# A change to a kernel

A Trainium2 kernel in Tile. Each change is traced through the code before it is run; then its result is given, and at the end why.

## The inputs

From the reference program:

~~~python
D_MODEL = 1024
BATCH = 1
SEQ = 2048
DEPTH = 1
N_META = 16
EPS = 1e-6
A_HEADS = 4
A_DK = 128
A_DV = 128
A_CONV = 4
A_CHUNK = 64
A_WK = A_HEADS * A_DK
A_WV = A_HEADS * A_DV
B_HEADS = 4
B_DK = 128
B_DV = 128
B_CHUNK = 16
B_WK = B_HEADS * B_DK
B_WV = B_HEADS * B_DV
PROJ_SPLITS = (A_WK, A_WK, A_WV, A_HEADS, A_HEADS, A_WV, B_WK, B_WK, B_WV, B_WV, D_MODEL, D_MODEL)
PROJ_WIDTH = sum(PROJ_SPLITS)
kernel_name = 'hybrid_gdn_hgrn2_gated_merge'
_first_inputs = setup_inputs
_narrow_inputs = setup_inputs
~~~

The reference program's inputs, by name, type and shape:

~~~text
x: float32 [1, 2048, 1024]
meta_tokens: float32 [16, 1024]
norm_w: float32 [1, 1024]
w_in: float32 [1, 1024, 6152]
conv_w: float32 [1, 4, 1536]
a_log: float32 [1, 4]
dt_bias: float32 [1, 4]
gnorm_a: float32 [1, 128]
gnorm_b: float32 [1, 128]
hgrn_lower_bounds: float32 [1, 512]
w_branch_a: float32 [1, 512, 1024]
w_branch_b: float32 [1, 512, 1024]
w_out: float32 [1, 1024, 1024]
final_norm_w: float32 [1024]
~~~

## The kernel

This version passes the check below. Parts that the changes do not touch are left out, as marked.

~~~python
from contextlib import ExitStack
from itertools import chain
import concourse.bass as bass
import concourse.tile as tile
from concourse import mybir
from concourse._compat import with_exitstack
F32 = mybir.dt.float32
F16 = mybir.dt.float16
U8 = mybir.dt.uint8
I32 = mybir.dt.int32
AF = mybir.ActivationFunctionType
ALU = mybir.AluOpType
AX = mybir.AxisListType
P = 128
D = 1024
KT = D // P
H = 4
NM = 16
TAPS = 4
EPS = 1e-6
XS = 1024.0
WS_EXP = 15
MS = 16384.0
TINY = 1e-30
YA, YB = 2.0 ** -20, 2.0 ** -19
OFS = 3000
AHEAD = 400
EARLY = 3
LV = 6
NTB = 1
YB_ = 3
HALF = (2, 6)
MOST = (0, 3, 6)
GATES = ("ga0", "ga1", "gb0", "gb1")
EVEN = (0, 2, 4, 6)
FIRST = (0, 1, 3, 4, 6)
DK = 128.0
OFF_Q, OFF_K, OFF_V, OFF_BA, OFF_Z = 0, 512, 1024, 1536, 1544
OFF_BQ, OFF_BF, OFF_BI, OFF_BG = 2056, 2568, 3080, 3592
OFF_GA, OFF_GB = 4104, 5128
LEVELS = [1, 2, 4, 8, 16, 32, 64]
C16 = {"ident": (0, 128), "gt": (128, 256), "le": (256, 384), "ones": (384, 512), "neg": (512, 1024)}
C32 = {"ident": (0, 128), "ones": (128, 256), "eye16": (256, 272), "nstrict": (272, 288),
       "lowb": (288, 320), "mA": (320, 321), "mB": (321, 322)}
@with_exitstack
def hybrid_kernel(ctx: ExitStack, tc: tile.TileContext, x, meta_tokens, norm_w, w_in, conv_w, a_log,
                  dt_bias, gnorm_a, gnorm_b, w_branch_a, w_branch_b, w_out, final_norm_w,
                  cst, out):
    nc = tc.nc
    V, A, G, T, SY = nc.vector, nc.scalar, nc.gpsimd, nc.tensor, nc.sync
    xf = x[0]
    of = out[0]
    seq = xf.shape[0]
    NCH = seq // P + 1
    NP_ = seq // (2 * P)
    NW = NCH * H
    cp = ctx.enter_context(tc.tile_pool(name="cp", bufs=1))
    wp = ctx.enter_context(tc.tile_pool(name="wp", bufs=6))
    sp = ctx.enter_context(tc.tile_pool(name="sp", bufs=3))
    tp = ctx.enter_context(tc.tile_pool(name="tp", bufs=2))
    xp = ctx.enter_context(tc.tile_pool(name="xp", bufs=2))
    ap = ctx.enter_context(tc.tile_pool(name="ap", bufs=1))
    ps = ctx.enter_context(tc.tile_pool(name="ps", bufs=2, space=bass.MemoryType.PSUM))
    dp = ctx.enter_context(tc.tile_pool(name="dp", bufs=1, space=bass.MemoryType.DRAM))
    k16 = cp.tile([P, 1024], F16, name="k16")
    k32 = cp.tile([P, 322], F32, name="k32")
    SY.dma_start(k32, cst[:, 1024 + 11 * 64:])
    def c16(n):
        a, b = C16[n]
        return k16[:, a:b]
    def c32(n):
        a, b = C32[n]
        return k32[:, a:b]
    A.preload_act_table_set("natural_log_exp_and_others")
    id32 = c32("ident")
    one = c32("ones")[:, 0:1]
    def psd(name="d"):
        return ps.tile([P, 512], F32, tag="d", name=name, bufs=3)
    def pse(name="e"):
        return ps.tile([P, 512], F32, tag="e", name=name, bufs=2)
    def pss(name="s"):
        return ps.tile([P, 512], F32, tag="s", name=name, bufs=2)
    def pso(name="o"):
        return ps.tile([P, 512], F32, tag="o", name=name, bufs=1)
    def raw_t(name, tag="raw"):
        return ap.tile([P, H, TAPS - 1 + 2 * P], F32, tag=tag, name=name, bufs=2 if tag == "raw" else 3)
    def acc_t(name):
        return raw_t(name, "acc").rearrange("p h i -> p (h i)")[:, :D]
    def rsqrt(dst, src, n, tag):
        t = tp.tile([P, n], F32, tag=f"rs{tag}", name=f"rs{tag}")
        V.tensor_scalar(dst.bitcast(I32), src.bitcast(I32), -0.5, float(0x5F3759DF), ALU.mult, ALU.add)
        for _ in range(3):
            V.tensor_tensor(t, dst, dst, ALU.mult)
            V.scalar_tensor_tensor(t, t, -0.5, src, ALU.mult, ALU.mult)
            V.scalar_tensor_tensor(dst, t, 1.5, dst, ALU.add, ALU.mult)
    def rows_to_cols(dst, src, n):
        st = tp.tile([n, P], F32, tag="r2c", name="r2c", bufs=1)
        SY.dma_start(st, src)
        pt = pss("r2cp")
        T.transpose(pt[:, :n], st, id32[:n, :n])
        V.tensor_copy(dst, pt[:, :n])
    nw = cp.tile([P, KT], F32, name="nw")
    rows_to_cols(nw, norm_w.rearrange("o (k p) -> (o k) p", p=P), KT)
    def load_small():
        cw = cp.tile([P, TAPS, 12], F32, name="cw")
        rows_to_cols(cw.rearrange("p j b -> p (j b)"), conv_w[0].rearrange("j (b p) -> (j b) p", p=P), TAPS * 12)
        gna = cp.tile([P, 1], F32, name="gna")
        gnb = cp.tile([P, 1], F32, name="gnb")
        SY.dma_start(gna, gnorm_a.rearrange("o p -> p o"))
        SY.dma_start(gnb, gnorm_b.rearrange("o p -> p o"))
        hv = cp.tile([1, 2, H], F32, name="hv")
        SY.dma_start(hv[:, 0, :], a_log)
        SY.dma_start(hv[:, 1, :], dt_bias)
        hb = cp.tile([P, 2, H], F32, name="hb")
        hbp = pss("hbp")
        T.matmul(hbp[:, :2 * H], c32("ones")[0:1, :], hv.rearrange("o a h -> o (a h)"), start=True, stop=True)
        V.tensor_copy(hb.rearrange("p a h -> p (a h)"), hbp[:, :2 * H])
        return cw, gna, gnb, hb
    def scale_of(stats, nt, tag):
        sc = cp.tile([P, 2], F32, name=f"sc_{tag}")
        s = sc[:, 0:1]
        np_ = psd("np")
        T.matmul(np_[:, 0:nt], c32("ones"), stats[:, :nt], start=True, stop=True)
        V.tensor_reduce(s, np_[:, 0:nt], AX.X, ALU.add)
        V.tensor_scalar(s.bitcast(I32), s.bitcast(I32), -0.5, float(0x5F3759DF + (WS_EXP << 23)), ALU.mult, ALU.add)
        V.tensor_scalar(s.bitcast(I32), s.bitcast(I32), 0x7F800000, None, ALU.bitwise_and)
        V.tensor_scalar(sc[:, 1:2], s, XS, None, ALU.mult)
        V.reciprocal(sc[:, 1:2], sc[:, 1:2])
        return sc
    def load_begin(parts, rows, tag, pool=None):
        w = (pool or wp).tile([P, KT, 2, 512], F16, tag="w", name=f"w_{tag}")
        raw = w.rearrange("p k a n -> p k (a n)").bitcast(F32)
        for (i0, src) in parts:
            SY.dma_start(raw[:, i0:i0 + 4, :], src)
        return w, raw, rows, tag
    def stats_steps(begun, dve=()):
        w, raw, rows, tag = begun
        stats = tp.tile([P, KT], F32, tag="stats", name="stats", bufs=4)
        for k in range(0, KT, 2):
            g = slice(k, k + 2)
            if k in dve:
                V.tensor_reduce(stats[:, g], raw[:, g, :], AX.X, ALU.max, apply_absolute_value=True)
                if rows is not None:
                    V.tensor_tensor(stats[:, g], stats[:, g], rows[:, g], ALU.mult)
                V.tensor_tensor(stats[:, g], stats[:, g], stats[:, g], ALU.mult)
            else:
                for j in (k, k + 1):
                    junk = sp.tile([P, 512], F16, tag="junk", name="junk", bufs=1)
                    sc = rows[:, j:j + 1] if rows is not None else 1.0
                    A.activation(junk, raw[:, j, :], AF.Square, scale=sc, accum_out=stats[:, j:j + 1])
            yield
        return w, raw, rows, tag, stats
    def split_steps(begun, dve=(), scale=None):
        E = scale or V
        w, raw, rows, tag, stats = begun
        sc = scale_of(stats, KT, tag)
        for k in range(KT):
            t = sp.tile([P, 512], F32, tag="st", name="wsc")
            if rows is not None:
                E.tensor_scalar(t, raw[:, k, :], rows[:, k:k + 1], sc[:, 0:1], ALU.mult, ALU.mult)
            else:
                V.tensor_scalar(t, raw[:, k, :], sc[:, 0:1], None, ALU.mult)
            A.activation(w[:, k, 0, :], t, AF.Copy)
            (V if k in dve else G).tensor_tensor(w[:, k, 1, :], t, w[:, k, 0, :], ALU.subtract)
            yield
        return w, sc[:, 1:2], sc[:, 0:1]
    def prepare(begun, dst, dve=((), ())):
        wsl[dst] = yield from split_steps((yield from stats_steps(begun, dve[0])), dve[1],
                                             G if dst in GATES else V)
        if dst in GATES:
            V.tensor_scalar(hu[:, GATES.index(dst):GATES.index(dst) + 1], wsl[dst][1], 0.5, None, ALU.mult)
    def run_steps(steps, n=None):
        for _ in (steps if n is None else range(n)):
            if n is not None and next(steps, steps) is steps:
                return
    def in_begin(off, tag, pool=None):
        ap = w_in[0][:, off:off + 512].rearrange("(k p) n -> p k n", p=P)
        return load_begin([(0, ap[:, 0:4, :]), (4, ap[:, 4:8, :])], nw, tag, pool)
    def br_begin(w, g, tag):
        ap = w[0].rearrange("(k p) n -> p k n", p=P)
        return load_begin([(0, ap[:, :, 0:512]), (4, ap[:, :, 512:1024])], g.broadcast_to([P, KT]), tag)
    def out_begin(i, pool):
        ap = w_out[0][:, i * 512:(i + 1) * 512].rearrange("(k p) n -> p k n", p=P)
        return load_begin([(0, ap[:, 0:4, :]), (4, ap[:, 4:8, :])], None, f"o{i}", pool)
    xs_d = [dp.tile([P, KT, 2, P if i == 0 else 2 * P], F16, name=f"xs_d{i}") for i in range(NP_ + 1)]
    ya_d = [dp.tile([P, H, 2, P], F16, name=f"ya_d{c}") for c in range(NCH)]
    yb_d = [dp.tile([P, H, 2, P], F16, name=f"yb_d{c}") for c in range(NCH)]
    uy = cp.tile([P, 2], F32, name="uy")
    ba = cp.tile([P, NCH, 2 * H], F32, name="ba")
    SPLITS = ((0, 0), (0, 1), (1, 0))
    def tok_major(po, xt, c0, wt, cols=512):
        for j in range(0, 512, cols):
            n = 0
            for k in range(KT):
                for (xa, wa) in SPLITS:
                    T.matmul(po[:, j:j + cols], xt[:, k, xa, c0:c0 + P], wt[:, k, wa, j:j + cols], start=(n == 0),
                             stop=(n == 23))
                    n += 1
    def ch_major(po, xt, c0, ncol, wt, h):
        n = 0
        for k in range(KT):
            for (xa, wa) in SPLITS:
                T.matmul(po, wt[:, k, wa, h * P:(h + 1) * P], xt[:, k, xa, c0:c0 + ncol],
                         start=(n == 0), stop=(n == 23))
                n += 1
    def heads(t):
        return t.rearrange("p (h i) -> p h i", h=H)
    cg = ExitStack()
    gp = cg.enter_context(tc.tile_pool(name="gp", bufs=1))
    wsl, beg = {}, {}
    hist = gp.tile([P, 3, H, TAPS - 1], F32, name="hist")
    G.memset(hist, 0.0)
    hu = cp.tile([P, 4], F32, name="hu")
    def conv(n, xt, pidx, dst, later=False, tag=None):
        nc_ = 1 if pidx == 0 else 2
        ntok = nc_ * P
        b = "qkv".index(n)
        raw = raw_t("raw", tag or ("raw" if n == "k" else "acc"))
        V.tensor_copy(raw[:, :, 0:TAPS - 1], hist[:, b])
        w = wsl[n][0]
        for g in range(2):
            pq = psd("pc")
            for j in range(2):
                if pidx == 0:
                    ch_major(pq[:, j * 256:j * 256 + NM], xt, P - NM, NM, w, 2 * g + j)
                else:
                    ch_major(pq[:, j * 256:(j + 1) * 256], xt, 0, 256, w, 2 * g + j)
            src = pq.rearrange("p (j i) -> p j i", j=2)
            if pidx == 0:
                A.activation(raw[:, 2 * g:2 * g + 2, TAPS - 1 + P - NM:TAPS - 1 + P], src[:, :, :NM], AF.Copy)
            else:
                with tc.high_priority(offset=OFS):
                    A.activation(raw[:, 2 * g:2 * g + 2, TAPS - 1:], src, AF.Copy)
        if pidx == 0:
            G.memset(raw[:, :, 0:TAPS - 1 + P - NM], 0.0)
        V.tensor_copy(hist[:, b], raw[:, :, ntok:ntok + TAPS - 1])
        def rows(h, j):
            return raw[:, h, j:j + ntok].rearrange("p (c i) -> p c i", c=nc_)
        for h in range(H):
            def wv(j):
                return cw[:, j, 4 * b + h:4 * b + h + 1]
            av = dst[:, h, 0:nc_]
            A.activation(av, rows(h, TAPS - 1), AF.Copy, scale=wv(TAPS - 1))
            for j in range(TAPS - 1):
                V.scalar_tensor_tensor(av, rows(h, j), wv(j), av, ALU.mult, ALU.add)
        def silu():
            th = raw[:, :, 0:ntok].rearrange("p h (c i) -> p h c i", c=nc_)
            for h in range(0, H, 2):
                A.activation(th[:, h:h + 2], dst[:, h:h + 2, 0:nc_], AF.Tanh, scale=0.5)
                V.scalar_tensor_tensor(dst[:, h:h + 2, 0:nc_], th[:, h:h + 2], 1.0, dst[:, h:h + 2, 0:nc_], ALU.add, ALU.mult)
        if later:
            return silu
        silu()
    def pair_tile(i):
        t = wp.tile([P, KT, 2, 512], F16, tag="w", name=f"pair{i}")
        t = t.rearrange("p k a n -> p (k a n)").bitcast(F32)
        kq = t[:, 0:2 * D].rearrange("p (h c a i) -> p h c a i", h=H, c=2, a=2)
        v = t[:, 2 * D:3 * D].rearrange("p (h c i) -> p h c i", h=H, c=2)
        lp = t[:, 3 * D:4 * D].rearrange("p (h a i) -> p h a i", h=H, a=2)
        return {"kq": kq, "k": kq[:, :, :, 0, :], "q": kq[:, :, :, 1, :], "v": v, "lp": lp}
    def xpair(p):
        t = xp.tile([P, KT, 2, 2 * P], F16, tag="x", name="x")
        SY.dma_start(t, xs_d[p + 1])
        return t
    def gate_tiles(c):
        if c % 3:
            t = raw_t("mix").rearrange("p h i -> p (h i)")[:, :D], acc_t("tb")
        else:
            t = mp.tile([P, 2, D], F32, tag="xm", name="gx")
            t = t[:, 0], t[:, 1]
        return [x.rearrange("p (a n) -> p a n", a=2) for x in t]
    def gate(c, xt, which, t, parts=(0, 1)):
        c0 = ((c - 1) % 2) * P
        for i in parts:
            n = f"g{which}{i}"
            j = 2 * "ab".index(which) + i
            pg = psd("pgate")
            tok_major(pg, xt, c0, wsl[n][0], 256 if c < 4 else 512)
            A.activation(t[:, i, :], pg, AF.Tanh, scale=hu[:, j:j + 1])
        return t
    bw = gp.tile([P, 2, KT, 2 * H], F16, name="bw")
    bst = gp.tile([P, KT, 2 * H], F32, name="bst")
    def load_ba():
        SY.dma_start(bst, w_in[0][:, OFF_BA:OFF_BA + 2 * H].rearrange("(k p) n -> p k n", p=P))
        stats = tp.tile([P, KT], F32, tag="stats", name="stats", bufs=4)
        sq = sp.tile([P, 512], F32, tag="st", name="sq")
        V.tensor_tensor(bst, bst, nw.unsqueeze(2).broadcast_to([P, KT, 2 * H]), ALU.mult)
        A.activation(sq[:, :KT * 2 * H], bst.rearrange("p k n -> p (k n)"), AF.Square, accum_out=stats[:, 0:1])
        sc = scale_of(stats, 1, "ba")
        A.activation(bw[:, 0], bst, AF.Copy, scale=sc[:, 0:1])
        V.scalar_tensor_tensor(bw[:, 1], bst, sc[:, 0:1], bw[:, 0], ALU.mult, ALU.subtract)
        return sc[:, 1:2]
    with ExitStack() as c1:
        p1 = c1.enter_context(tc.tile_pool(name="p1", bufs=1))
        p2 = c1.enter_context(tc.tile_pool(name="p1b", bufs=2))
        k8 = p1.tile([P, 11 * 64], U8, name="k8")
        Tbs = [p1.tile([P, 4 * 64, 4], F32, name=f"Tb{i}") for i in range(NTB)]
        S = p1.tile([P, H, P], F32, name="S_b")
        PTs = [p1.tile([P, H, P], F32, name=f"PT{i}") for i in range(2)]
        def xload(c):
            h = acc_t("hx")
            if c == 0:
                V.memset(h, 0.0)
                SY.dma_start(h[P - NM:P, :], meta_tokens)
            else:
                SY.dma_start(h, xf[(c - 1) * P:c * P, :])
            return h
        def xprep(h, xt, c0):
            ss = tp.tile([P, 1], F32, tag="ssx", name="ssx")
            junk = xt[:, 0:4, :, c0:c0 + P]
            A.activation(junk, h.rearrange("p (k a i) -> p k a i", k=4, a=2), AF.Square, accum_out=ss)
            ms = tp.tile([P, 1], F32, tag="msx", name="msx")
            V.tensor_scalar(ms, ss, 1.0 / D, EPS, ALU.mult, ALU.add)
            r = tp.tile([P, 1], F32, tag="rx", name="rx")
            rsqrt(r, ms, 1, "x")
            V.tensor_scalar(r, r, XS, None, ALU.mult)
            hs = [xt[:, :, a, c0:c0 + P] for a in range(2)]
            hk = h.rearrange("p (k i) -> p k i", k=KT)
            A.activation(hs[0], hk, AF.Copy, scale=r)
            V.scalar_tensor_tensor(hs[1], hk, r, hs[0], ALU.mult, ALU.subtract)
            for a in range(2):
                pt = ps.tile([P, KT, P], F16, tag="d", name="xT", bufs=3)
                for k in range(KT):
                    T.transpose(pt[:, k, :], hs[a][:, k, :], c16("ident"))
                with tc.high_priority(offset=OFS):
                    if a == 0:
                        A.activation(hs[a], pt, AF.Copy)
                    else:
                        V.tensor_copy(hs[a], pt)
        def ba_proj(c, xt, c0):
            pb = psd("pba")
            n = 0
            for k in range(KT):
                for (xa, wa) in SPLITS:
                    T.matmul(pb[:, :2 * H], xt[:, k, xa, c0:c0 + P], bw[:, wa, k, :], start=(n == 0), stop=(n == 23))
                    n += 1
            V.tensor_copy(ba[:, c, :], pb[:, :2 * H])
        def log1pexp(L, X):
            V.tensor_scalar(L.bitcast(I32), X.bitcast(I32), 0x7FFFFFFF, None, ALU.bitwise_and)
            A.activation(L, L, AF.Exp, scale=-1.0)
            A.activation(L, L, AF.Ln, bias=one)
        def project(xt, n, dst, L, j):
# ... lines 343 to 350 left out
            for g in range(2):
                X = dst[:, 2 * g:2 * g + 2, 0:n, 0:P]
                if n == 1:
                    G.memset(X[:, :, :, 0:P - NM], 0.0)
                    for h in range(2):
                        A.activation(X[:, h, 0, P - NM:], p4[2 * g + h][:, 0:NM], AF.Copy, scale=u)
                else:
                    pq = psd("pq")
                    for h in range(2):
# ... lines 360 to 362 left out
                L = p2.tile([P, 2, 2, P], F32, tag="L", name="L")[:, :, 0:n]
                log1pexp(L, X)
                yield g, X, L
        def query(xt):
            qx = p2.tile([P, H, 2, 3 * P // 2], F32, tag="qx", name="qx")
            for g, X, L in project(xt, 2, qx, "q", "bq"):
                mark["V"] = V.scalar_tensor_tensor(L, X, 0.0, L, ALU.min, ALU.subtract)
                mark["A"] = A.activation(L, L, AF.Exp)
                V.tensor_tensor(X, X, L, ALU.mult)
            return qx
        def front_f(xt, n):
            ff = p1.tile([P, H, 2, P], F32, tag="ff", name="ff")
            kk = raw_t("kk")[:, :, 0:2 * P].rearrange("p h (c i) -> p h c i", c=2)
            for g, X, L in project(xt, n, ff, "f", "bf"):
                kg = kk[:, 2 * g:2 * g + 2, 0:n]
                V.scalar_tensor_tensor(kg, X, 0.0, L, ALU.max, ALU.add)
                A.activation(kg, kg, AF.Exp, scale=-1.0)
                V.scalar_tensor_tensor(X, X, 0.0, L, ALU.min, ALU.subtract)
            return kk, ff
        def front_i(c, xt, c0):
            wi, ui = wsl["bi"][:2]
            v = p2.tile([P, H, P], F32, tag="v", name="v")
            pi = psd("pi")
            tok_major(pi, xt, c0, wi)
            with tc.high_priority(offset=OFS):
                A.activation(v, heads(pi), AF.Copy, scale=ui)
            return v
        def front_g(c, xt, c0):
            wg, ug = wsl["bg"][:2]
            sg = p2.tile([P, H, P], F32, tag="sg", name="sg")
            L = p2.tile([P, H, P], F32, tag="L", name="Lg")
            pg = psd("pg")
            tok_major(pg, xt, c0, wg)
            with tc.high_priority(offset=OFS):
                A.activation(sg, heads(pg), AF.Copy, scale=ug)
            log1pexp(L, sg)
            V.scalar_tensor_tensor(L, sg, 0.0, L, ALU.min, ALU.subtract)
            A.activation(L, L, AF.Exp)
            G.tensor_tensor(sg, sg, L, ALU.mult)
            return sg
        def decays(Tb, f):
            def row(s):
                a = 4 * (64 - P // s)
                return Tb[:, a:a + 4 * (P // (2 * s)) if s < P else a + 4]
            fv = f.rearrange("p h (n z t) -> p h n z t", z=2, t=2)
            V.tensor_tensor(row(2)[:, :, 1:3].rearrange("p (h n) z -> p h n z", h=H), fv[:, :, :, :, 0], fv[:, :, :, :, 1], ALU.add)
            for s in LEVELS[1:]:
                src = row(s)
                if s < 64:
                    sv = src.rearrange("p (n z) t -> p n z t", z=2)
                    a, b = sv[:, :, :, 1], sv[:, :, :, 2]
                else:
                    a, b = (src[:, :, j:j + 1].broadcast_to([P, H, 2]) for j in (1, 2))
                V.tensor_tensor(row(2 * s)[:, :, 1:3], a, b, ALU.add)
# ... lines 417 to 419 left out
        def lv_tile(name):
            return p1.tile([P, H, P], F32, tag="lv", name=name, bufs=LV)
        def blocks(t, s):
            return t.rearrange("p h (n z t) -> p (h n) z t", z=2, t=s)
        def scan1(c, kk, ff, qx, i, v, sg):
# ... lines 425 to 427 left out
            def pairs(t):
                return t.rearrange("p h (n t) -> p h n t", t=2)
            def times(K, s, a):
                n = lv_tile("lv")
                E = G if a == 2 else V
                E.tensor_tensor(blocks(n, s), blocks(K, s),
                                row(s)[:, :, a:a + 2].unsqueeze(3).broadcast_to([P, 2 * H * P // (4 * s), 2, s]), ALU.mult)
                return n
            K = lv_tile("K2")
            G.tensor_tensor(pairs(K)[:, :, :, 0], pairs(k)[:, :, :, 0], pairs(f)[:, :, :, 1], ALU.mult)
            A.activation(pairs(K)[:, :, :, 1], pairs(k)[:, :, :, 1], AF.Copy)
            if c > 0:
                PT = PTs[c % 2]
# ... lines 441 to 443 left out
                Q = lv_tile("Q2")
# ... lines 445 to 451 left out
                        T.matmul(plv[:, j], k[:, 2 * g + j], qx[:, 2 * g + j, i], start=True, stop=True)
                    V.copy_predicated(PT[:, hs], k8[:, 0:P].unsqueeze(1).broadcast_to([P, 2, P]), plv[:, :, 0:P])
                    V.copy_predicated(pairs(PT[:, hs])[:, :, :, 1], k8[:, P:P + 64].unsqueeze(1).broadcast_to([P, 2, 64]),
                                      plv[:, :, P:])
            for l, s in enumerate(LEVELS[1:]):
                if c > 0:
                    if s < 32:
                        pl = pse("pl")
                        for h in range(H):
                            T.matmul(pl[:, h * P:(h + 1) * P], K[:, h], Q[:, h], start=True, stop=True)
                        a = P + 64 + l * P
                        V.copy_predicated(PT, k8[:, a:a + P].unsqueeze(1).broadcast_to([P, H, P]), heads(pl))
                    else:
                        if s == 32:
                            plv = heads(pse("pl"))
                        for h in range(H):
                            for a in range(0, P, 2 * s):
                                T.matmul(plv[a:a + s, h, a + s:a + 2 * s], K[:, h, a:a + s], Q[:, h, a + s:a + 2 * s],
                                         start=True, stop=True)
                        for a in range(0, P, 2 * s):
                            A.activation(PT[a:a + s, :, a + s:a + 2 * s], plv[a:a + s, :, a + s:a + 2 * s], AF.Copy)
                    Q = times(Q, s, 0)
                K = times(K, s, 2)
            pk = pse("pk")
            for h in range(H):
                T.transpose(pk[:, h * P:(h + 1) * P], K[:, h, :], id32)
            kd = p1.tile([P, H, P], F32, tag="kd", name="kd")
            A.activation(kd, heads(pk), AF.Copy)
            if c > 0:
                po = pso("po")
                for h in range(H):
                    T.matmul(po[:, h * P:(h + 1) * P], Q[:, h, :], S[:, h, :], start=True, stop=False)
                    T.matmul(po[:, h * P:(h + 1) * P], PT[:, h, :], v[:, h, :], start=False, stop=True)
            pu = pss("pu")
            for h in range(H):
                T.matmul(pu[:, h * P:(h + 1) * P], kd[:, h, :], v[:, h, :], start=True, stop=True)
            if c == 0:
                V.tensor_copy(S, heads(pu))
                return
            for h in range(H):
                V.scalar_tensor_tensor(S[:, h, :], S[:, h, :], row(P)[:, h, 1:2], pu[:, h * P:(h + 1) * P], ALU.mult, ALU.add)
            ss = tp.tile([P, H], F32, tag="ssb", name="ssb")
            for h in range(H):
                A.activation(kd[:, h, :], po[:, h * P:(h + 1) * P], AF.Square, accum_out=ss[:, h:h + 1])
            V.tensor_scalar(ss, ss, 1.0 / (DK * DK), EPS, ALU.mult, ALU.add)
            r = tp.tile([P, H], F32, tag="rb", name="rb")
            rsqrt(r, ss, H, "b")
            V.tensor_scalar(r, r, uy[:, 1:2], None, ALU.mult)
            finish(c, heads(po), r, sg, sg, yb_d, p1, "o")
        def finish(c, po, r, sg, y, y_d, pool, psx):
            for h in range(H):
                V.scalar_tensor_tensor(y[:, h, :], po[:, h, :], r[:, h:h + 1], sg[:, h, :], ALU.mult, ALU.mult)
            yp = pool.tile([P, 2, H, P], F16, tag="yp", name="yp", bufs=1)
            A.activation(yp[:, 0], y, AF.Copy)
            G.tensor_tensor(yp[:, 1], y, yp[:, 0], ALU.subtract)
            pt = ps.tile([P, H, 2, P], F16, tag=psx, name="yT", bufs=1 if psx == "o" else 2)
            for a in range(2):
                for h in range(H):
                    T.transpose(pt[:, h, a, :], yp[:, a, h, :], c16("ident"))
            yt = pool.tile([P, H, 2, P], F16, tag="yt", name="yt", bufs=1)
            A.activation(yt, pt, AF.Copy)
            SY.dma_start(y_d[c], yt)
        xt = xp.tile([P, KT, 2, 2 * P], F16, tag="x", name="x0")
        xnext = xp.tile([P, KT, 2, 2 * P], F16, tag="x", name="x")
        h0 = xload(0)
        mark = {}
        def begin(n, off):
            beg[n] = in_begin(off, n)
        def ready_slice(n, most=MOST):
            run_steps(prepare(beg[n], n, (HALF, most)))
        begin("bf", OFF_BF)
        for i, dst in enumerate((k16, k8)):
            n = dst.shape[1]
            t = raw_t("kst").rearrange("p h i -> p (h i)")
            SY.dma_start(t[:, :n], cst[:, 1024 * i:1024 * i + n])
            G.tensor_scalar(dst, t[:, :n], 1.0, 0.0, ALU.mult, ALU.add)
        for t in PTs + Tbs:
            G.memset(t, 0.0)
        for t in Tbs:
            G.memset(t[:, :, 0:4:3], 1.0)
        h1 = xload(1)
        begin("bq", OFF_BQ)
        h2 = xload(2)
        xprep(h0, xt, 0)
        begin("bi", OFF_BI)
        begin("bg", OFF_BG)
        ready_slice("bf", FIRST)
        SY.dma_start(xs_d[0], xt[:, :, :, 0:P])
        f0 = front_f(xt, 1)
        xprep(h1, xnext, 0)
        xprep(h2, xnext, P)
        f1 = front_f(xnext, 2)
        ready_slice("bq")
        qx = query(xnext)
        ready_slice("bi")
        prev = (0, *f0, None, 0, front_i(0, xt, 0), None)
        x0 = xt
        for p in range(NP_):
            xt = xnext
            c = 2 * p + 1
            for i in range(2):
                scan1(*prev)
                if i == 0:
                    if p > 0:
                        f1 = front_f(xt, 2)
                        qx = query(xt)
                    SY.dma_start(xs_d[p + 1], xt)
                if p == 0 and i == 0:
                    ready_slice("bg")
                    V.tensor_scalar(uy[:, 1:2], wsl["bg"][2], YB * XS, DK ** -0.5, ALU.mult, ALU.mult)
                got = front_i(c + i, xt, i * P), front_g(c + i, xt, i * P)
                if p == 0 and i == 0:
                    uba = load_ba()
                    cw, gna, gnb, hb = load_small()
                    ba_proj(0, x0, 0)
                prev = (c + i, *f1, qx, i, *got)
                ba_proj(c + i, xt, i * P)
                if p < NP_ - 1:
                    if i == 0:
                        xnext = xp.tile([P, KT, 2, 2 * P], F16, tag="x", name="x")
                    xprep(xload(c + 2 + i), xnext, i * P)
                if p > 0:
                    with tc.issue_after(mark["A"].ins), tc.issue_after(mark["V"].ins):
                        run_steps(bg, 2)
            if p == 0:
                beg["k"] = in_begin(OFF_K, "ak")
                beg["v"] = in_begin(OFF_V, "av")
                bg = chain(prepare(beg["k"], "k"), prepare(beg["v"], "v"))
        scan1(*prev)
        run_steps(bg)
        x0 = xp.tile([P, KT, 2, 2 * P], F16, tag="x", name="x")
        SY.dma_start(x0[:, :, :, 0:P], xs_d[0])
        xt = xpair(0)
        prs = [pair_tile(0)]
        beg["q"] = in_begin(OFF_Q, "aq")
        def taps(n):
            b = "qkv".index(n)
            V.tensor_scalar(cw[:, :, 4 * b:4 * b + 4], cw[:, :, 4 * b:4 * b + 4], wsl[n][1], None, ALU.mult)
        ends = []
        for n in "kv":
            taps(n)
            ends.append(conv(n, x0, 0, prs[0][n], True, "acc"))
        prs.append(pair_tile(1))
        ends.append(conv("k", xt, 1, prs[1]["k"], True))
        V.tensor_scalar(uy[:, 1:2], wsl["bg"][1], XS / YB, None, ALU.mult)
        bav = ba.rearrange("p c (a h) -> p a c h", a=2)
        lg = gp.tile([P, 2, NCH, H], F32, name="lg")
        V.tensor_scalar(lg, bav, uba, None, ALU.mult)
        V.tensor_tensor(lg[:, 1], lg[:, 1], hb[:, 1, :].unsqueeze(1).broadcast_to([P, NCH, H]), ALU.add)
        V.tensor_scalar(lg[:, 0], lg[:, 0], -1.0, None, ALU.mult)
        sft = gp.tile([P, 2, NCH, H], F32, name="sft")
        V.tensor_scalar(sft.bitcast(I32), lg.bitcast(I32), 0x7FFFFFFF, None, ALU.bitwise_and)
        A.activation(sft, sft, AF.Exp, scale=-1.0)
        last_ln = A.activation(sft, sft, AF.Ln, bias=one)
        V.scalar_tensor_tensor(sft, lg, 0.0, sft, ALU.max, ALU.add)
        beta = gp.tile([P, NCH, H], F32, name="beta")
        A.activation(beta, sft[:, 0], AF.Exp, scale=-1.0)
        A.activation(hb[:, 0, :], hb[:, 0, :], AF.Exp)
        V.scalar_tensor_tensor(lg[:, 1], sft[:, 1], -1.0, hb[:, 0, :].unsqueeze(1).broadcast_to([P, NCH, H]),
                               ALU.mult, ALU.mult)
        gv = lg[:, 1]
        gh = gp.tile([P, 2, NCH, H], F16, name="gh")
        V.tensor_scalar(gh[:, 0], gv, -60000.0, None, ALU.max)
        V.scalar_tensor_tensor(gh[:, 1], gv, -60000.0, gh[:, 0], ALU.max, ALU.subtract)
        g32 = gp.tile([P, 2, NCH, H], F32, name="g32")
        V.tensor_copy(g32, gh)
        eG = gp.tile([P, NCH, H], F32, name="eG")
        eR = gp.tile([P, NCH, H], F32, name="eR")
        eL = gp.tile([P, NCH, H], F32, name="eL")
        for dst, msk in ((eG, "le"), (eR, "gt"), (eL, "ones")):
            pg = psd("pg3")
            for a in range(2):
                T.matmul(pg[:, :NW], c16(msk), gh[:, a].rearrange("p c h -> p (c h)"), start=(a == 0), stop=(a == 1))
            A.activation(dst.rearrange("p c h -> p (c h)"), pg[:, :NW], AF.Exp)
        with tc.issue_after(last_ln.ins):
            for e in ends:
                e()
        conv("v", xt, 1, prs[1]["v"])
        run_steps(prepare(beg["q"], "q", ((), EVEN)))
        beg["z"] = in_begin(OFF_Z, "az")
        taps("q")
        conv("q", x0, 0, prs[0]["q"])
        conv("q", xt, 1, prs[1]["q"])
        run_steps(prepare(beg["z"], "z", ((), EVEN)))
    mp = cg.enter_context(tc.tile_pool(name="mp", bufs=1))
    def branch(c, y_d, w, t):
        y = mp.tile([P, H, 2, P], F16, tag="y", name="y", bufs=YB_)
        SY.dma_start(y, y_d[c])
        for i in range(2):
            pb = pse("pbr")
            n = 0
            for h in range(H):
                for (xa, wa) in SPLITS:
                    T.matmul(pb, y[:, h, xa, :], w[0][:, 4 * i + h, wa, :], start=(n == 0), stop=(n == 11))
                    n += 1
            V.scalar_tensor_tensor(t[:, i, :], t[:, i, :], 1.0, pb, ALU.add, ALU.mult)
    with ExitStack() as c2:
        p1 = c2.enter_context(tc.tile_pool(name="q1", bufs=1))
        p2 = c2.enter_context(tc.tile_pool(name="q2", bufs=2))
        S = p1.tile([P, H, P], F32, name="S_a")
        G.memset(S, 0.0)
        XTs = [p1.tile([P, H, P], F32, name=f"XT{i}") for i in range(2)]
        X64s = [p1.tile([64, H, 64], F32, name=f"X64{i}") for i in range(2)]
        for t in XTs + X64s:
            G.memset(t, 0.0)
        def prep(c, pr, i):
            kq, vt_src = pr["kq"][:, :, i], pr["v"][:, :, i]
            LP = pr["lp"] if i == 0 else p1.tile([P, H, 2, P], F32, tag="LP", name="LP")
            pk = pse("pkt")
            for h in range(H):
                T.transpose(pk[:, h * P:(h + 1) * P], kq[:, h, 0, :], id32)
            ssq = tp.tile([P, 2, H], F32, tag="ssq", name="ssq")
            kt = p1.tile([P, H, P], F32, tag="kt", name="kt", bufs=3)
            for h in range(H):
                A.activation(kt[:, h, :], pk[:, h * P:(h + 1) * P], AF.Square, accum_out=ssq[:, 0, h:h + 1])
            A.activation(kt, heads(pk), AF.Copy)
            if c > 0:
                pq = pse("pqt")
                for h in range(H):
                    T.transpose(pq[:, h * P:(h + 1) * P], kq[:, h, 1, :], id32)
                for h in range(H):
                    A.activation(LP[:, h, 0, :], pq[:, h * P:(h + 1) * P], AF.Square, accum_out=ssq[:, 1, h:h + 1])
            else:
                V.tensor_copy(ssq[:, 1], ssq[:, 0])
            V.tensor_scalar(ssq, ssq, 4.0 * EPS, None, ALU.add)
            rr = tp.tile([P, 3, H], F32, tag="rr", name="rr", bufs=4)
            rsqrt(rr[:, 0:2].rearrange("p a h -> p (a h)"), ssq.rearrange("p a h -> p (a h)"), 2 * H, "k")
            sb2 = tp.tile([P, H], F32, tag="sb2", name="sb2")
            V.scalar_tensor_tensor(sb2, ssq[:, 0], 0.5, rr[:, 0], ALU.mult, ALU.mult)
            V.tensor_tensor(rr[:, 0], rr[:, 0], rr[:, 0], ALU.mult)
            V.tensor_tensor(rr[:, 0], rr[:, 0], beta[:, c, :], ALU.mult)
            V.tensor_scalar(rr[:, 1], rr[:, 1], DK ** -0.5, None, ALU.mult)
            V.tensor_tensor(rr[:, 2], rr[:, 0], eR[:, c, :], ALU.mult)
            pv = pse("pvt")
            for h in range(H):
                T.transpose(pv[:, h * P:(h + 1) * P], vt_src[:, h], id32)
            vt = p1.tile([P, H, P], F32, tag="vt", name="vt", bufs=2)
            for h in range(H):
                A.activation(vt[:, h, :], pv[:, h * P:(h + 1) * P], AF.Copy, scale=sb2[:, h:h + 1])
            gm = p1.tile([P, 2, H, P], F16, tag="gd", name="gm")
            for a in range(2):
                for h in range(H):
                    G.tensor_scalar(gm[:, a, h, :], c16("le"), g32[:, a, c, h:h + 1], 0.0, ALU.mult, ALU.add)
            pe = pse("pdec")
            T.matmul(pe, c16("ident"), c16("neg"), start=True, stop=False)
            for a in range(2):
                T.matmul(pe, c16("gt"), gm[:, a].rearrange("p h i -> p (h i)"), start=False, stop=(a == 1))
            dec = p1.tile([P, H, P], F32, tag="gd", name="dec")
            A.activation(dec, heads(pe), AF.Exp)
            for g in range(2):
                pl = pse("pkq")
                for j in range(2):
                    h = 2 * g + j
                    T.matmul(pl[:, j * 256:(j + 1) * 256], kq[:, h, 0, :], kq[:, h].rearrange("p a i -> p (a i)"),
                             start=True, stop=True)
                for j in range(2):
                    h = 2 * g + j
                    V.scalar_tensor_tensor(LP[:, h], pl[:, j * 256:(j + 1) * 256].rearrange("p (a i) -> p a i", a=2),
                                           rr[:, 0, h:h + 1], dec[:, h, :].unsqueeze(1).broadcast_to([P, 2, P]),
                                           ALU.mult, ALU.mult)
            return kt, vt, LP, rr
        def inverse(LPs, XT_, X64_):
            n = len(LPs) * H
            Uc = p1.tile([P, H, 32], F32, tag="Uc", name="Uc")
            for i, LP in enumerate(LPs):
                for b in range(4):
                    q = slice(32 * b, 32 * b + 32)
                    A.activation(Uc[q, i * H:(i + 1) * H, :], LP[q, :, 0, q], AF.Copy)
            Uc = Uc[:, :n]
            U = p1.tile([P, H, 16], F32, tag="U16", name="U16")[:, :n]
            R = p1.tile([P, H, 16], F32, tag="R16", name="R16")[:, :n]
            Y = p1.tile([P, H, 16], F32, tag="Y16", name="Y16")[:, :n]
            V.tensor_scalar(U, Uc[:, :, 0:16], c32("mA"), None, ALU.mult)
            V.scalar_tensor_tensor(U, Uc[:, :, 16:32], c32("mB"), U, ALU.mult, ALU.add)
            V.tensor_tensor(U, U, c32("nstrict").unsqueeze(1).broadcast_to([P, n, 16]), ALU.mult)
            V.tensor_copy(Y, c32("eye16").unsqueeze(1).broadcast_to([P, n, 16]))
            hv_ = [slice(0, n // 2), slice(n // 2, n)]
            for c in range(15, 0, -1):
                for e in hv_:
                    V.stream_shuffle(R[:, e, c:], Y[:, e, c:], [c] * 16 + [16 + c] * 16)
                for e in hv_:
                    V.tensor_tensor(R[:, e, c:], R[:, e, c:], U[:, e, c:c + 1].broadcast_to([P, n // 2, 16 - c]), ALU.mult)
                for e in hv_:
                    V.tensor_tensor(Y[:, e, c:], Y[:, e, c:], R[:, e, c:], ALU.add)
            Mt = p1.tile([P, H, 32], F32, tag="Mt", name="Mt")[:, :n]
            V.tensor_tensor(Mt, Uc, c32("lowb").unsqueeze(1).broadcast_to([P, n, 32]), ALU.mult)
            CT = p1.tile([P, H, 32], F32, tag="CT", name="CT")[:, :n]
            C = p1.tile([P, H, 32], F32, tag="CC", name="CC")[:, :n]
            V.tensor_scalar(CT[:, :, 0:16], Y, c32("mA"), None, ALU.mult)
            V.tensor_scalar(CT[:, :, 16:32], Y, c32("mB"), None, ALU.mult)
            V.transpose(C.rearrange("p h i -> p (h i)"), CT.rearrange("p h i -> p (h i)"))
            py = pso("py")
            pyv = py.rearrange("p (h i) -> p h i", i=32)
            for e in range(n):
# ... lines 746 to 748 left out
            Y1 = p1.tile([P, H, 32], F32, tag="Y1", name="Y1")[:, :n]
# ... lines 750 to 758 left out
            for i, (LP, XT, X64) in enumerate(zip(LPs, XT_, X64_)):
# ... lines 760 to 767 left out
                Y2 = p1.tile([P, H, 32], F32, tag="Y2", name="Y2")
# ... lines 769 to 791 left out
                Y3 = p1.tile([P, H, 64], F32, tag="Y3", name="Y3")
# ... lines 793 to 799 left out
        def zgate(xt, c0):
            pz = psd("pzg")
            tok_major(pz, xt, c0, wsl["z"][0], 256)
            uz = tp.tile([P, 1], F32, tag="uz", name="uz")
            V.tensor_scalar(uz, wsl["z"][1], 0.5, None, ALU.mult)
            zs = p2.tile([P, H, P], F32, tag="zs", name="zs")
            A.activation(zs, heads(pz), AF.Tanh, scale=uz)
            V.scalar_tensor_tensor(zs, zs, 1.0, heads(pz), ALU.add, ALU.mult)
            return zs
        def scan2(c, kq, kt, vt, LP, rr, XT, zs):
            w = p1.tile([P, H, P], F32, tag="wy", name="w2")
            if c == 0:
                V.tensor_copy(w, vt)
            else:
# ... lines 814 to 819 left out
                ne = tp.tile([P, H], F32, tag="ne", name="ne")
# ... lines 821 to 824 left out
                o = p1.tile([P, H, P], F32, tag="o2", name="o2")
# ... lines 826 to 830 left out
            yd = p1.tile([P, H, P], F32, tag="wy", name="yd")
# ... lines 832 to 842 left out
            ys = p1.tile([P, H, P], F32, tag="yy", name="ys")
# ... lines 844 to 848 left out
            ss = tp.tile([P, H], F32, tag="ssa", name="ssa")
            y = p1.tile([P, H, P], F32, tag="yy", name="y")
# ... lines 851 to 856 left out
            r = tp.tile([P, H], F32, tag="ra", name="ra")
# ... lines 858 to 860 left out
        def stage(c, pr, i):
            kt, vt, LP, rr = prep(c, pr, i)
            XT = XTs[c % 2]
            inverse([LP], [XT], X64s[c % 2:c % 2 + 1])
            return (c, pr["kq"][:, :, i], kt, vt, LP, rr, XT)
        def gate_begin(n):
            beg[n] = in_begin((OFF_GA if n[1] == "a" else OFF_GB) + 512 * int(n[2]), n)
            return prepare(beg[n], n)
        def xpair_mid(p):
            if p % 3 != 2:
                return xpair(p)
            t = mp.tile([P, KT, 2, 2 * P], F16, tag="xm", name="xm")
            SY.dma_start(t, xs_d[p + 1])
            return t
        prev = stage(0, prs[0], 0) + (None,)
        for p in range(NP_):
            pr, pn = prs[(p + 1) % 2], prs[p % 2]
            for i in range(2):
                c = 2 * p + 1 + i
# ... lines 880 to 883 left out
                prev = prev + (zs,)
                if p < NP_ - 1:
                    if i == 0:
                        xn = xpair_mid(p + 1)
                        conv("k", xn, p + 2, pn["k"])
                        conv("q", xn, p + 2, pn["q"])
                        if p == NP_ - 2:
                            bg = chain(gate_begin("ga0"), gate_begin("ga1"))
                    else:
                        conv("v", xn, p + 2, pn["v"])
                        if p == NP_ - 2:
                            run_steps(bg, 13)
                            bg2 = gate_begin("gb0")
                elif i == 0:
                    run_steps(bg)
                    gt = {j: gate_tiles(j) for j in (1, 2, 3)}
                    xg = {1: xpair(0)}
                    xg[2] = xg[1]
                    gate(1, xg[1], "a", gt[1][0])
                else:
                    bg3 = gate_begin("gb1")
                    run_steps(bg2)
                    xg[3] = xg[4] = xpair(1)
                    gate(2, xg[2], "a", gt[2][0])
                    beg["bra"] = br_begin(w_branch_a, gna, "bra")
                    run_steps(bg3)
                    for j in (1, 2):
                        gate(j, xg[j], "b", gt[j][1], (0,))
# ... lines 912 to 915 left out
            xt = xn
        beg["brb"] = br_begin(w_branch_b, gnb, "brb")
        ready = [(j, *gt[j]) for j in (1, 2, 3)]
        with tc.high_priority(offset=AHEAD):
            scan2(*prev)
        run_steps(prepare(beg["bra"], "bra", ((), EVEN)))
        for c in range(1, EARLY + 1):
            branch(c, ya_d, wsl["bra"], gt[c][0])
        V.tensor_scalar(uy[:, 0:1], wsl["z"][1], 0.5 * XS / YA, None, ALU.mult)
    with ExitStack() as c3:
        p1 = c3.enter_context(tc.tile_pool(name="r1", bufs=1))
        p2 = c3.enter_context(tc.tile_pool(name="r2", bufs=2))
        wx = c3.enter_context(tc.tile_pool(name="wx", bufs=2))
        fnw = p1.tile([P, D], F32, name="fnw")
        SY.dma_start(fnw, final_norm_w.rearrange("(o d) -> o d", o=1).broadcast_to([P, D]))
        def gates(c):
            if c % 2 == 1:
                xg[c] = xg[c + 1] = xpair((c - 1) // 2)
            t = gate_tiles(c)
            for w in range(2):
                gate(c, xg[c], "ab"[w], t[w])
            return c, *t
        beg["o0"], beg["o1"] = out_begin(0, wx), out_begin(1, wx)
        run_steps(prepare(beg["brb"], "brb", ((), EVEN)))
        wba, wbb = wsl["bra"], wsl["brb"]
        run_steps(prepare(beg["o0"], "o0", (HALF, EVEN)))
        run_steps(prepare(beg["o1"], "o1", (HALF, EVEN)))
        wo = [wsl["o0"], wsl["o1"]]
        us = p1.tile([P, 4], F32, name="us")
# ... lines 945 to 949 left out
        def merge(c, mix, tb):
            if c > EARLY:
                branch(c, ya_d, wba, mix)
            h = acc_t("hres").rearrange("p (a n) -> p a n", a=2)
            SY.dma_start(h, xf[(c - 1) * P:c * P, :].rearrange("t (a n) -> t a n", a=2))
            branch(c, yb_d, wbb, tb)
            V.tensor_scalar(mix, mix, fA, None, ALU.mult)
            V.scalar_tensor_tensor(mix, tb, fB, mix, ALU.mult, ALU.add)
            mm = tp.tile([P, 4], F32, tag="mm", name="mm")
# ... lines 959 to 963 left out
            ms = p1.tile([P, 2, KT, P], F16, tag="ms", name="ms")
# ... lines 965 to 967 left out
            mt = p1.tile([P, 2, KT, P], F16, tag="mt", name="mt")
            for a in range(2):
                pt = ps.tile([P, KT, P], F16, tag="s", name="mT")
                for k in range(KT):
                    T.transpose(pt[:, k, :], ms[:, a, k, :], c16("ident"))
                if a == 0:
                    A.activation(mt[:, a], pt, AF.Copy)
                else:
                    V.tensor_copy(mt[:, a], pt)
            ss = tp.tile([P, 1], F32, tag="ssf", name="ssf")
# ... lines 978 to 987 left out
            r = tp.tile([P, 1], F32, tag="rf", name="rf")
            rsqrt(r, ss, 1, "f")
            hf = h.rearrange("p a n -> p (a n)")
            V.scalar_tensor_tensor(hf, hf, r, fnw, ALU.mult, ALU.mult)
            SY.dma_start(of[(c - 1) * P:c * P, :], hf)
        for c in range(1, NCH):
            merge(*ready.pop(0))
            if c + 3 < NCH:
                ready.append(gates(c + 3))
    cg.close()
def _constants():
# ... lines 999 to 1024 left out
_INS = ["x", "meta_tokens", "norm_w", "w_in", "conv_w", "a_log", "dt_bias", "gnorm_a", "gnorm_b",
        "w_branch_a", "w_branch_b", "w_out", "final_norm_w"]
def kernel(**inputs):
# ... lines 1028 to 1036 left out
    for name, a in given.items():
        arrays[f"in_{name}_dram"] = a
        args.append(nc.dram_tensor(f"in_{name}_dram", a.shape, _mybir.dt.from_np(a.dtype), kind="ExternalInput").ap())
    o = nc.dram_tensor("out_0_dram", given["x"].shape, _mybir.dt.float32, kind="ExternalOutput").ap()
# ... lines 1041 to 1045 left out
~~~

## The check

Each version is built for the chip and then run in the instruction-level simulator with its race detector on. The run must end, and the outputs must be finite and agree with the reference within bounds. A version can fail by a data race, a semaphore race, a deadlock, NaN or inf, wrong values, a read of memory that it has not written, or a refusal by the build. The simulator fills memory that was never written with NaN and refuses most reads of bytes that still belong to an earlier tile. Tile gives a tile its slot at its first write; tiles of one tag take their slots in the order in which the code first writes them, while other ready work may be reordered; a deadlock over slots is found when the kernel is built.

## Change 1, to the kernel above

~~~diff
--- before.py
+++ after.py
@@ -559,13 +559,26 @@
                 if p == 0 and i == 0:
                     ready_slice("bg")
                     V.tensor_scalar(uy[:, 1:2], wsl["bg"][2], YB * XS, DK ** -0.5, ALU.mult, ALU.mult)
-                got = front_i(c + i, xt, i * P), front_g(c + i, xt, i * P)
+                last = p == NP_ - 1
+                if i == 0 or not last:
+                    got = front_i(c + i, xt, i * P), front_g(c + i, xt, i * P)
+                    ba_proj(c + i, xt, i * P)
+                else:
+                    got = got2
+                if i == 0 and last:
+                    got2 = front_i(c + 1, xt, P), front_g(c + 1, xt, P)
+                    ba_proj(c + 1, xt, P)
+                    prs = [pair_tile(0), pair_tile(1)]
+                    beg["q"] = in_begin(OFF_Q, "aq")
+                    beg["z"] = in_begin(OFF_Z, "az")
+                    bg = chain(bg, prepare(beg["q"], "q"), prepare(beg["z"], "z"))
+                    x0 = xp.tile([P, KT, 2, 2 * P], F16, tag="x", name="x")
+                    SY.dma_start(x0[:, :, :, 0:P], xs_d[0])
                 if p == 0 and i == 0:
                     uba = load_ba()
                     cw, gna, gnb, hb = load_small()
                     ba_proj(0, x0, 0)
                 prev = (c + i, *f1, qx, i, *got)
-                ba_proj(c + i, xt, i * P)
                 if p < NP_ - 1:
                     if i == 0:
                         xnext = xp.tile([P, KT, 2, 2 * P], F16, tag="x", name="x")
@@ -578,12 +591,8 @@
                 beg["v"] = in_begin(OFF_V, "av")
                 bg = chain(prepare(beg["k"], "k"), prepare(beg["v"], "v"))
         scan1(*prev)
-        run_steps(bg)
-        x0 = xp.tile([P, KT, 2, 2 * P], F16, tag="x", name="x")
-        SY.dma_start(x0[:, :, :, 0:P], xs_d[0])
+        run_steps(bg, 3)
         xt = xpair(0)
-        prs = [pair_tile(0)]
-        beg["q"] = in_begin(OFF_Q, "aq")
         def taps(n):
             b = "qkv".index(n)
             V.tensor_scalar(cw[:, :, 4 * b:4 * b + 4], cw[:, :, 4 * b:4 * b + 4], wsl[n][1], None, ALU.mult)
@@ -591,7 +600,6 @@
         for n in "kv":
             taps(n)
             ends.append(conv(n, x0, 0, prs[0][n], True, "acc"))
-        prs.append(pair_tile(1))
         ends.append(conv("k", xt, 1, prs[1]["k"], True))
         V.tensor_scalar(uy[:, 1:2], wsl["bg"][1], XS / YB, None, ALU.mult)
         bav = ba.rearrange("p c (a h) -> p a c h", a=2)
@@ -627,12 +635,11 @@
             for e in ends:
                 e()
         conv("v", xt, 1, prs[1]["v"])
-        run_steps(prepare(beg["q"], "q", ((), EVEN)))
-        beg["z"] = in_begin(OFF_Z, "az")
+        run_steps(bg, 13)
         taps("q")
         conv("q", x0, 0, prs[0]["q"])
         conv("q", xt, 1, prs[1]["q"])
-        run_steps(prepare(beg["z"], "z", ((), EVEN)))
+        run_steps(bg)
     mp = cg.enter_context(tc.tile_pool(name="mp", bufs=1))
     def branch(c, y_d, w, t):
         y = mp.tile([P, H, 2, P], F16, tag="y", name="y", bufs=YB_)
~~~

### Trace

1. The hunks, in the diff's order.
- Chunk loop, projections: `front_i`, `front_g` and `ba_proj(c + i, ...)` go under `if i == 0 or not last`. `ba_proj` now stands before the `if p == 0 and i == 0` block. It touches `bw`, `ba` and PSUM tag "d".
- Last pair, i == 0: `got2` is computed early (tags "v", "sg", "L"), with `ba_proj(c + 1, ...)`. Then come the pair tiles, loads of q and z (tag "w", bufs=6), a longer `bg` chain, and `x0` in tag "x" (bufs=2).
- The old `ba_proj` line after `prev = ...` is removed.
- After the loop: `run_steps(bg, 3)` replaces the full drain. The `x0`, `prs` and `beg["q"]` lines are gone.
- `prs.append(pair_tile(1))` is removed.
- End of the block: `run_steps(bg, 13)` replaces the preparation of q, and `run_steps(bg)` replaces that of z.

2. Loop constants. seq = 2048, P = 128, so NCH = 17 and NP_ = 8. `last` is true at p = 7 only.

3. First trip, p = 0, i = 0, c = 1. The code runs `scan1(*prev)`, then the xs_d store, `ready_slice("bg")` and the `uy` line. Since i == 0, it then runs `front_i(1, ...)`, `front_g(1, ...)` and `ba_proj(1, xt, 0)`. The second new `if` is false, because `last` is false. Only after that does the unchanged block run: `uba = load_ba()`, `load_small()`, `ba_proj(0, x0, 0)`.

4. What does `ba_proj(1, xt, 0)` read? Its matmul is `T.matmul(pb[:, :2 * H], xt[:, k, xa, c0:c0 + P], bw[:, wa, k, :], ...)`, 24 matmuls with both halves of `bw`. Who writes `bw` before this? It is made by `bw = gp.tile([P, 2, KT, 2 * H], F16, name="bw")`, which only names it. The writers are `A.activation(bw[:, 0], bst, AF.Copy, ...)` and `V.scalar_tensor_tensor(bw[:, 1], ...)`, both inside `load_ba`. The printed code calls `load_ba` in one place, after this read. The earlier calls, `front_f`, `query` and `ready_slice`, use `wsl` tiles and never `bw`. The hidden lines inside `scan1` and `project` come from code in which `bw` was filled only by `load_ba`, and the diff does not alter them.

5. Could scheduling put `load_ba` before the read? Dependencies follow the order of the code: a read traced before the write gives a write-after-read edge, so the writes to `bw` wait for the 24 matmuls. In the old order `load_ba()` came first and `ba_proj(c + i, ...)` stood after `prev = ...`, so the read followed the write. The move turns that around on every schedule. `bw` also has no slot at this point, since a slot comes with the first write. The matmuls therefore read bytes that `bw` has never held. Left to run, `V.tensor_copy(ba[:, c, :], pb[:, :2 * H])` would carry NaN into chunk 1's `ba`, and on to `lg`, `beta` and `gv`. The read itself comes first.

6. Is chunk 0 affected? `ba_proj(0, x0, 0)` still follows `load_ba`, and the new `x0` is bound only at p = 7, so chunk 0 uses the old tile. At p = 0, i = 1, `ba_proj(2, ...)` also comes after `load_ba`. Only chunk 1 is hit.

7. Step counts of `bg`. One `prepare` yields 4 + 8 = 12 times. Trips p = 1..6 take 6 * 2 * 2 = 24 yields: k's 12 and v's 12. `wsl["v"]` is not yet set then. At p = 7, i = 0 the chain is extended before `run_steps(bg, 2)`; the 25th `next` finishes v and yields q's first. After i = 1 q is at 4, and after `run_steps(bg, 3)` at 7. Then 13 more: q's 8 to 12 are five, the next `next` sets `wsl["q"]`, and z reaches 8. `taps("q")` finds its entry. The final `run_steps(bg)` takes z's last four and sets `wsl["z"]`. The counts hold.

8. Tag "w", six slots. Written in order: bf, bq, bi, bg, k, v, then q, z, pair0, pair1. q and z need two slots back. bf and bq have their last readers in `front_f` and `query` at p = 7, i = 0, emitted earlier. The pair tiles need bi and bg, last read by `got2`, also emitted earlier. The pair tiles are first written in `conv`, after q and z, so `pair_tile` being called before the loads does not matter. No slot cycle appears.

9. Tag "x", two slots. At p = 7 the live tile is `xt`; that of p = 6 had its last reader at p = 6, i = 1. The new `x0` takes its slot. `xpair(0)` then takes that of p = 7's `xt`, whose readers, `got2` and the store to `xs_d[8]` among them, are all emitted. The load of `xs_d[0]` follows the store made before the loop. This closes.

10. Tags "v" and "sg", bufs=2. At p = 7, i = 0, `scan1(*prev)` for chunk 14 precedes both new pairs, so chunks 15 and 16 fill the two slots and chunk 14's are released by earlier code. At i = 1 `scan1` of chunk 15 frees one. `got = got2` passes chunk 16's tiles to `prev`. Tag "L" tiles are consumed within each front. No trouble.

11. Legality: the added calls use existing operand shapes, and no new instruction form appears. Removing the late `run_steps(bg)` takes no wait away beyond what tile accesses give.

12. Weighing. Slots, step counts and names at p = 7 come out right. The moved `ba_proj` reads `bw` ahead of its only writers in the first trip, on any schedule. NaN in `ba` would be a later symptom of the same read, and a complaint of the builder about a tile with no slot would be the same fault under another name. The forecast is a failure as a read of memory never written.

Verdict before the run: it reads memory that it has not written, or goes out of bounds (chance of passing: 3 in 100).

### Result

The version read memory that it had not written, or went out of bounds.

~~~text
RuntimeError: Attempt to read data for sbuf tensor bw_139 (id: 14) accessed memory that's uninitialized
~~~

## Trying a fix

Step 4 found it: the message's `bw_139` is the tile `bw`, and `ba_proj(1, xt, 0)` reads it before `load_ba`. The repair must put that read behind the writers; restoring its old place, guarded so chunk 16 is not projected twice, leaves the early `got2` work alone.

~~~diff
--- before.py
+++ after.py
@@ -563,5 +563,4 @@
                 if i == 0 or not last:
                     got = front_i(c + i, xt, i * P), front_g(c + i, xt, i * P)
-                    ba_proj(c + i, xt, i * P)
                 else:
                     got = got2
@@ -580,4 +579,6 @@
                     ba_proj(0, x0, 0)
                 prev = (c + i, *f1, qx, i, *got)
+                if i == 0 or not last:
+                    ba_proj(c + i, xt, i * P)
                 if p < NP_ - 1:
                     if i == 0:
~~~

Chunk 1's projection now follows `load_ba`, and chunks 0 to 16 are each projected once. At p = 7 the read of `xt` for chunk 15 comes after the load of `x0`, which takes the other "x" slot, and before `xpair(0)`. The remaining risk is a fault in the early q, z and `x0` loads that the first stop hid; the counts of `bg` and six "w" slots close, so a pass is likely. Chance of passing: 88 in 100.

The patched version passed the check.

The run confirms the order: with chunk 1's `ba_proj` below `load_ba()`, the check passes, though the patched version was not run on a chip. The patch cures the fault and adds no wait beyond the tile's own. It gives up the earlier place of `ba_proj` for chunks 1 and 15; for chunks 2 to 14 no instruction stands between the two places, and chunk 16's early projection stays. Lifting the setup block above `got = ...` would also put the writers first.

## Why change 1 failed

The deciding rule is that Tile derives dependencies in code order, so a read written first does not wait for a write that stands below it. The refused read bears this out. In the kernel before the change, `ba_proj(c + i, ...)` stood after `prev = ...`, below the setup block, and that placement alone protected chunk 1.

A chip would be harmed too (not run). It would compute `ba[:, 1, :]` from whatever SBUF held.

The trace in hindsight. Steps 3 to 5 decided it: the order in the first trip, the two writers, and the direction of the edge. These steps hold.

The recount agrees. A `prepare` yields 4 + 8 = 12 times; p = 1 to 6 makes 24 `next` calls; q stands at 4 after p = 7 and at 7 after `run_steps(bg, 3)`; 13 more give q's last five and eight of z.

Step 12 left open whether the builder would object first. It did not: the program was built, and the read was refused in the simulator. That build already bore on steps 7 to 11, since a missing `wsl` entry, a deadlock over slots or a refused instruction form would have stopped it there. The failing run said nothing about the values made at p = 7. The patched version keeps the early `got2`, the loads of q, z and `x0`, and the step counts, and it passed with its outputs in bounds.

Step 4 set aside left-out lines of `scan1` and `project`. The message names only the tile, not its reader, but the patch bears the step out: it passed with `scan1` of chunk 0 and the first calls of `project` still ahead of `load_ba()`.

To carry over. When a call is moved up inside a loop whose first trip also holds a one-time setup, list each tile the call reads and check that the setup writing it still stands above the call in that first trip.
